# A change to a kernel

A Trainium2 kernel in raw Bass. Each change is traced through the code before it is run; then its result is given, and at the end why.

## The inputs

From the reference program:

~~~python
D_MODEL = 1024
BATCH = 1
SEQ = 256
DEPTH = 1
GRID_W = 64
D_MIX = D_MODEL
HEAD_DIM = 64
N_Q_HEADS = 8
N_KV_HEADS = 2
GQA_GROUP = N_Q_HEADS // N_KV_HEADS
ATTN_W = N_Q_HEADS * HEAD_DIM
KV_W = N_KV_HEADS * HEAD_DIM
LRU_W = D_MIX - ATTN_W
LRU_BLOCKS = 8
LRU_BW = LRU_W // LRU_BLOCKS
LRU_C = 8.0
CONV_W = 4
CONV_PAD_L = 2
ROPE_THETA = 10000.0
ROPE_HALF = HEAD_DIM // 2
Q_BLOCK = 128
N_EXPERTS = 32
TOP_K = 4
D_FF = D_MODEL
SWIGLU_ALPHA = 1.702
SWIGLU_LIMIT = 7.0
MOE_BLOCK = 256
NORM_EPS = 1e-5
IN_W = ATTN_W + 2 * KV_W + 2 * LRU_W
DEPTH_2 = 2
MEM_LEN = 256
N_EVEN = (DEPTH_2 + 1) // 2
N_ODD = DEPTH_2 // 2
EPS = 1e-6
A_HEADS = 4
A_WIDTH = D_MODEL // 2
HEAD_DIM_2 = A_WIDTH // A_HEADS
IDX_HEADS = 16
IDX_DIM = 64
TOPK_MAX = 256
ROPE_THETA_2 = 500000.0
POOL_WINDOWS = (2, 4, 8, 16)
B_WIDTH = D_MODEL - A_WIDTH
POOL_GROUP = B_WIDTH // len(POOL_WINDOWS)
AB_SIZES = (A_WIDTH, A_WIDTH, A_WIDTH, B_WIDTH, IDX_HEADS * IDX_DIM, IDX_HEADS, IDX_DIM)
C_HEADS = 4
def setup_inputs(seed=0):
    out = dict(first_inputs(seed))
    for name, value in second_inputs(seed + 1).items():
        if name != "x":
            out[name + "_2"] = value
    return out
def setup_inputs(seed=0):
    import zlib
    import numpy as np
    out = dict(_drawn_inputs(seed))
    spreads = {}
    factors = {'b_gate': 7.039,
     'b_up': 8.0,
     'b_down': 6.932,
     'norm_cross_2': 8.0,
     'norm_mem_2': 5.876,
     'a_q_norm_2': 8.0,
     'a_k_norm_2': 8.0,
     'conv_b_in_2': 5.544,
     'conv_dw_b_2': 3.117,
     'conv_ln_b_2': 6.406,
     'cross_q_norm_2': 8.0,
     'cross_k_norm_2': 8.0}
    for name, (base, spread) in spreads.items():
        noise = np.random.default_rng([zlib.crc32(name.encode()), seed]).standard_normal(out[name].shape)
        drawn = base * np.exp(spread * noise) if base else spread * noise
        out[name] = __import__('jax').numpy.asarray(drawn.astype(out[name].dtype))
    for name, factor in factors.items():
        out[name] = (out[name] * factor).astype(out[name].dtype)
    return out
~~~

## The kernel

This version passes the check below. Parts that the changes do not touch are left out, as marked.

~~~python
from contextlib import ExitStack
import numpy as np
import concourse.bass as bass
from concourse import mybir
F32 = mybir.dt.float32
I32 = mybir.dt.int32
ALU = mybir.AluOpType
ACT = mybir.ActivationFunctionType
AX = mybir.AxisListType.X
P = 128
T = 256
D = 1024
C = D // P
UNIT = 2048
RING = 12
E = 32
NARROW = 64
# ... lines 18 to 20 left out
NG = FF2 // 256
# ... lines 22 to 24 left out
IDX = 64
INDEX_BANKS = (0, 1, 6, 7)
ROUNDS = 64 // 8
FAR = -3.0e38
TAKEN = -3.4e38
# ... lines 30 to 38 stand in the diff
    AT[_name] = N_UNITS
    N_UNITS += _n
HELD = 8
EARLY = AT["w_out"]
assert EARLY % HELD == 0 and RING == 12
# ... lines 44 to 47 left out
def slot_of(u):
    return u % HELD if u < EARLY else (u - EARLY) % RING
def loads_of(u):
    if u < EARLY:
        return u // HELD + 1
    return (u - EARLY) // RING + 1 + (EARLY // HELD if slot_of(u) < HELD else 0)
# ... lines 54 to 75 left out
RES = {1: 0, 3: 1, 4: 2, 5: 3, 6: 4, 7: 5}
STATS = (0, 2, 3, 5, 7, 9, 11, 13)
DEVS = (0, 2, 4, 8, 10, 12, 14, 16)
SCALED = {0: 0, 2: 1, 3: 2, 4: 3, 5: 4, 6: 5, 7: 6}
UNSCALED = {2: 0, 3: 2, 4: 3, 5: 4, 6: 5, 7: 6}
def stat_bank(n):
# ... lines 82 to 89 stand in the diff
    def mark(self, ins):
        ins.then_inc(self.sem, 1)
        self.n += 1
    def settle(self):
        self.eng.wait_ge(self.sem, self.offset + self.n)
    def link(self, ins):
        self.mark(ins)
        self.settle()
def build(nc, x, mem, stream, vecs, tables, moe_b, b_down, w_router, b_router, mem_kv, out):
    with ExitStack() as ctx:
        def sb(name, shape, dt=F32):
            return ctx.enter_context(nc.sbuf_tensor(name, shape, dt))
        def sem(name):
            return ctx.enter_context(nc.semaphore(name))
        ring = sb("ring", [P, RING, UNIT])
        xT = sb("xT", [P, C, T])
        xn = sb("xn", [P, C, T])
        xg = sb("xg", [P, C, T])
        sq = sb("sq", [P, C, T])
# ... lines 109 to 114 left out
        tsq = sb("tsq", [P, 2, 512])
        tv = sb("tv", [P, 2, 512])
        prob = sb("prob", [P, 2, 2, T])
        pT = sb("pT", [P, 2, 2, T])
        std = sb("std", [P, 512])
        rinv = sb("rinv", [P, 512])
# ... lines 121 to 128 left out
        un = sb("un", [P, 2, T])
# ... lines 130 to 135 left out
        PS = [ctx.enter_context(nc.psum_tensor(f"bank{i}", [P, 512], F32)) for i in range(8)]
# ... lines 137 to 140 left out
        def reg(a, *shape, rows=P):
            n = int(np.prod(shape))
            v = B[0:rows, a:a + n]
            if len(shape) == 2:
                return v.rearrange("p (a b) -> p a b", a=shape[0])
            if len(shape) == 3:
                return v.rearrange("p (a b c) -> p a b c", a=shape[0], b=shape[1])
            return v
        def two(bank):
            return PS[bank][:, :].rearrange("p (a t) -> p a t", a=2)
        def over(ap, n):
            return ap.unsqueeze(1).broadcast_to((P, n, ap.shape[-1]))
# ... lines 153 to 165 left out
        def spare(t, a, *shape):
            v = t[:, :, :].rearrange("p a b -> p (a b)")[:, a:a + int(np.prod(shape))]
            return v.rearrange("p (a b) -> p a b", a=shape[0]) if len(shape) == 2 else v
# ... lines 169 to 177 left out
        G = reg(7680, 2, E + 1)
# ... lines 179 to 186 left out
        GT = reg(8192, T)
# ... lines 188 to 198 left out
        dv = reg(4640, 2, 512)
        up = reg(5664, 4, 272)
# ... lines 201 to 213 left out
        co = [reg(10240, 8, T), reg(2048, 8, T)]
        rmem = reg(12304, T)
        def held(i, a):
            return ring[:, HELD + i, :].rearrange("p (a b) -> p a b", a=a)
        memT = held(0, 8)
# ... lines 219 to 226 stand in the diff
        csg = reg(6400, 2, T)
        ON_PE = (7,)
# ... lines 229 to 236 left out
        kept = {8: (reg(0, UNIT),), 9: (reg(UNIT, UNIT),), 7: (reg(2 * UNIT, UNIT),),
                10: (flat4(prob), flat4(pT)), 11: (flat(tsq), flat(tv))}
        kept_count = 16 * sum(len(parts) for parts in kept.values())
        GATE_BANKS = (4, 5, 6, 7, 0, 1, 4, 5)
        hstd = [std[:, :], prob[:, 0, :, :].rearrange("p b t -> p (b t)"), prob[:, 1, 0, :]]
# ... lines 242 to 256 stand in the diff
            f_sig f_h conv_sig hp_ready diag_ready dwc_mm cross_ready hc_pe hc_dve lnsum_mm lnd_ready lnsq_ready
            lnstd_ready lnz_ready lnsig_ready yc_ready out_stored""".split()
        S = {n: sem(n) for n in names}
        moe_sem_names = """sel_ready selg_ready selT_mm selT_ready xa_mm xgt_ready xs_mm xs_ready y_mm y_ready
            y_zero y_half wscat_mm chain chain2
            g_mm g_ready u_mm u_ready tg_mm tu_mm sig_in sig_ready h_ready""".split()
# ... lines 263 to 265 left out
        block = ctx.enter_context(nc.Block())
        @block.sync
        def _(sp):
# ... lines 269 to 272 left out
            sp.dma_start(xT[:], x).then_inc(S["x_loaded"], 16)
            for u in range(HELD):
                if u == 2:
                    sp.dma_start(ring[:, HELD, :], mem).then_inc(S["mem_loaded"], 16)
# ... lines 277 to 401 left out
        def _(pe):
            def tile(u, t, n=P):
                return ring[:, slot_of(u), t * P:t * P + n]
            def await_unit(u):
                pe.wait_ge(landed[slot_of(u)], 16 * loads_of(u))
            def stationary(u, dst, rhs, ready=None, after=None):
                await_unit(u)
                for m in range(2):
                    for k in range(C):
                        if ready is not None and m == 0:
                            pe.wait_ge(ready[0], ready[1] + k // ready[2] + 1)
                        mm = pe.matmul(dst[:, m, :], tile(u, m * C + k), rhs[:, k, :], start=(k == 0),
                                       stop=(k == C - 1))
                        if after is not None and (m, k) in after:
                            after[m, k]()
                mm.then_inc(S["units_done"], 1)
            def gained(n):
                return S["xg_ready"], C * n, 1
            def normed(n):
                return S["xn_ready"], 4 * SCALED[n], 2
            def stat(n):
                pe.wait_ge(S["ssum_ready"], n + 1)
                for b in range(2):
                    for c in range(2):
                        mm = pe.matmul(PS[stat_bank(n)][:, b:b + 1], sq[:, c, b * P:(b + 1) * P], tb("ones")[:, 0:1],
                                       start=(c == 0), stop=(c == 1))
                if n == 2:
                    pe.wait_ge(S["unsum_ready"], 1)
                    for b in range(2):
                        mm = pe.matmul(PS[stat_bank(n)][:, 2 + b:3 + b], un[:, 0, b * P:(b + 1) * P],
                                       tb("ones")[:, 0:1], start=True, stop=True)
                mm.then_inc(S["stat_mm"], 1)
            def spread(n):
                pe.wait_ge(S["std_ready"], DEVS[n] + (4 if n == 2 else 2))
                for bank, src in ((4, nst), (7, nst2)) if n == 2 else ((stat_bank(n), nst),):
                    for b in range(2):
                        mm = pe.matmul(PS[bank][:, b * P:(b + 1) * P], src[:, b:b + 1].broadcast_to((P, P)),
                                       tb("ident"), start=True, stop=True)
                mm.then_inc(S["stat_mm"], 1)
            def first_unit(n, u, dst):
                stationary(u, dst, xg, gained(n), {(0, 7): lambda: stat(n), (1, 4): lambda: spread(n)})
# ... lines 443 to 668 left out
            def tokens_major(g):
# ... lines 670 to 675 left out
                mm.then_inc(S["tok_mm"], 1)
# ... lines 677 to 692 left out
            def gates_major():
                pe.wait_ge(S["lg_ready"], 3)
                for tk in range(2):
# ... lines 696 to 702 stand in the diff
                gates_major()
# ... lines 704 to 710 stand in the diff
                    mm = pe.matmul(bank[:, tk * P:(tk + 1) * P], selg[:, tk, :], tb("ident"), start=True,
                                   stop=True)
# ... lines 713 to 715 left out
            def pick_tokens(n, w):
                pe.wait_ge(M["sel_ready"], n + 1)
                for tk in range(2):
                    for h in range(2):
                        at = 512 * (h ^ w)
# ... lines 721 to 729 left out
            def scatter_halves(n, part):
                if part == 0:
                    pe.wait_ge(M["y_zero"], n + 1)
                for c in ((0, 4, 1, 5), (2, 6, 3, 7))[part]:
                    rows = slice(NARROW * (c // 4), NARROW * (c // 4 + 1))
# ... lines 735 to 739 left out
            def weights(e, j, kk, h):
                if isinstance(e, int) and j in kept:
                    at = D * kk + 512 * h
                    part = UNIT // len(kept[j])
# ... lines 744 to 840 left out
                def down(j, kk, h):
                    f = 2 * (j - 8) + kk
                    mm = pe.matmul(PS[6 + h][:, :], hT[f // 4][:, f % 4, :], weights(e, j, kk, h),
                                   start=(f == 0), stop=(f == C - 1))
                    if frees and kk == h == 0:
                        mm.then_inc(S["units_done"], 1)
                    return mm
# ... lines 848 to 954 left out
            for j in range(4):
# ... lines 956 to 967 left out
                else:
                    for i in range(4):
                        at = 4 * (j - 2) + i
# ... lines 971 to 988 left out
            await_unit(u)
            pe.wait_ge(S["pooled_ready"], 4)
# ... lines 991 to 993 left out
            def score2(a, bank):
                pe.wait_ge(S["dqn_ready"], 4)
# ... lines 996 to 1000 left out
            def output2(a, bank):
                h = a - 8
                for kb in range(2):
# ... lines 1004 to 1014 stand in the diff
            heads(8, 4, score2, output2, pooled_part)
            for j in range(4):
                part_linear(AT["ab_out"] + j, j, mix, (0, 1, 2, 3), False, (S["o_ready"], 9) if j == 0 else None)
            def cross(l):
                cq, c_o = AT[f"cq{l}"], AT[f"co{l}"]
# ... lines 1020 to 1051 left out
                score(first, two(2)).then_inc(S["score_mm"], 1)
                head_sum(4 * l + 2, PS[5])
                score(first + 1, two(3)).then_inc(S["score_mm"], 1)
# ... lines 1055 to 1060 left out
            def head_sum(p, bank):
                pe.wait_ge(S["cqsum_ready"], p + 1)
                for b in range(2):
                    at = T + 2 * (p % 4) + b
                    mm = pe.matmul(bank[:, at:at + 1], tsq[:, p % 2, b * P:(b + 1) * P],
                                   tb("ones")[:, 0:1], start=True, stop=True)
# ... lines 1067 to 1099 stand in the diff
                if j >= 4:
                    pe.wait_ge(S["hp_ready"], j - 3)
                if j == 0:
                    first_unit(5, AT["conv_in"], two(0))
# ... lines 1104 to 1108 left out
            for t in range(TAPS):
                pe.wait_ge(S["diag_ready"], t + 1)
                for h in range(2):
                    mm = pe.matmul(PS[4 + t % 2][halves[(h + t) % 2], 0:T], diag[halves[h], t % NDIAG, :],
                                   hp[halves[h], c, t:t + T], start=(t < 2), stop=(t == TAPS - 2),
                                   skip_group_check=True)
# ... lines 1115 to 1151 left out
                key_scales(1, 0, 4)
                key_scales(1, 1, 7)
# ... lines 1154 to 1160 stand in the diff
                wide_pass(e, e, True)
                pe.br(f"pe_kept{e}_done")
# ... lines 1163 to 1172 left out
        def _(act):
            chain = Chain(act, S["act_chain"])
            def f(out_, in_, fn, **kw):
                return act.activation(out_, in_, fn, **kw)
            def squares(n, j):
                if n == 0:
                    act.wait_ge(S["x_loaded"], 32)
                elif n == 2:
                    act.wait_ge(S["xmoe_ready"], j + 1)
                else:
                    act.wait_ge(S["res_ready"], 4 * RES[n] + j + 1)
                f(sq[:, 2 * j:2 * j + 2, :], xT[:, 2 * j:2 * j + 2, :], ACT.Square).then_inc(S["sq_ready"], 1)
            def deviation(n, eps):
                if n == 0:
                    act.wait_ge(S["vec_loaded"], 32)
                act.wait_ge(S["stat_mm"], STATS[n] + 1)
                f(nst[:, :], PS[stat_bank(n)][:, 0:2], ACT.Sqrt, scale=1.0 / D, bias=V(eps)).then_inc(S["std_ready"], 1)
            def copy_spread(n):
                act.wait_ge(S["stat_mm"], STATS[n] + 2)
                f(rb[:, :], PS[7 if n == 2 else stat_bank(n)][:, 0:T], ACT.Copy).then_inc(S["rb_ready"], 1)
            def norm(n, eps="eps6"):
                for j in range(4):
                    squares(n, j)
                deviation(n, eps)
                copy_spread(n)
# ... lines 1198 to 1326 left out
            for a in range(8):
# ... lines 1328 to 1335 left out
                if a % 2:
                    act.wait_ge(S["o_mm"], a + 1)
                    f(at1[:, a // 2, :], two(4)[:, 0, :], ACT.Copy).then_inc(S["o_ready"], 2)
            act.wait_ge(S["o_ready"], 8)
            f(sq[:, 0:4, :], at1[:, :, :], ACT.Square).then_inc(S["osq_ready"], 1)
# ... lines 1341 to 1346 left out
            for tk in range(2):
                last = f(exr[:, tk, :], lg[:, tk, 0:E], ACT.Exp, bias=gs[:, tk:tk + 1])
            last.then_inc(S["gex_ready"], 1)
            act.wait_ge(S["std_ready"], DEVS[1] + 2)
            for g in range(4):
                act.wait_ge(S["tok_mm"], g + 1)
                f(xtok[:, g // 2, 512 * (g % 2):512 * (g % 2) + 512], PS[6 + g % 2][:, :], ACT.Identity,
                  scale=nst[:, g // 2:g // 2 + 1])\
# ... lines 1355 to 1362 stand in the diff
                f(xgt, PS[4][:, :], ACT.Copy).then_inc(M["xgt_ready"], 1)
            def copy_xs(n):
                act.wait_ge(M["xs_mm"], nth(n, 0))
                f(xs[:, :, :], PS[5][:, :].rearrange("p (c n) -> p c n", c=4), ACT.Copy).then_inc(M["xs_ready"], 1)
            def widen_xs(n):
# ... lines 1368 to 1373 left out
                f(xw[:, 0:4, NARROW:WIDE], pb[:, :, NARROW:WIDE], ACT.Copy).then_inc(M["xs_ready"], 1)
            def selected(n, bank):
                act.wait_ge(M["selT_mm"], n + 1)
                f(selgT, bank[:, 0:T], ACT.Copy).then_inc(M["selT_ready"], 1)
            def halves(n):
                for kind in range(2):
                    name, dst = (("g", gA), ("u", uA))[kind]
                    act.wait_ge(M[f"{name}_mm"], nth(n, 0))
                    f(dst[0], PS[4 + kind][:, :], ACT.Copy).then_inc(M[f"{name}_ready"], 1)
# ... lines 1383 to 1463 left out
            for j in range(4):
                act.wait_ge(S["units_done"], AT["dk"] + j + 1)
                if j >= 2:
                    act.wait_ge(S["dstat_mm"], j - 1)
                f(tsq[:, j % 2, :], PS[2 + j % 2][:, :], ACT.Square).then_inc(S["dsq_ready"], 1)
                f(dqk[:, 2 * j:2 * j + 2, :], two(2 + j % 2), ACT.Identity, scale=V("ak" if j < 2 else "aq"))\
                    .then_inc(S["dqk_ready"], 1)
                for h in range(4 * j, 4 * j + 4):
                    relu(h)
                if j < 2:
                    act.wait_ge(S["dstat_mm"], j + 1)
                    if j:
                        act.wait_ge(S["dqn_ready"], 1)
                    f(std[:, :], PS[4][:, :], ACT.Sqrt, scale=1.0 / P, bias=V("eps6")).then_inc(S["dstd_ready"], 1)
            act.wait_ge(S["dstat_mm"], 4)
# ... lines 1479 to 1493 stand in the diff
                first = 12 + 4 * l
                def query(j):
                    p = 4 * l + j
                    if j == 0:
                        await_first(cross_norm(l))
# ... lines 1499 to 1505 left out
                    for c in range(2):
                        last = f(cqn[l][:, 2 * j + c, :], src[:, c, :], ACT.Identity,
                                 scale=V(f"cqg{l}", c))
                    last.then_inc(S["cq_raw"], 1)
# ... lines 1510 to 1520 left out
                f(rq[:, 0:6], PS[5][:, T:T + 6], ACT.Sqrt, scale=1.0 / T, bias=V("eps6")).then_inc(S["cqstd_ready"], 1)
                heads(first, 4, rq, lambda a: two(2 + a % 2),
# ... lines 1523 to 1540 stand in the diff
                f(diag[:, t % NDIAG, :], fold, ACT.Copy, scale=V("dw", ON_PE[0] * TAPS + t))\
                    .then_inc(S["diag_ready"], 1)
            for j in range(8):
                if j == 2:
                    chain.settle()
# ... lines 1546 to 1586 left out
        def _(dve):
# ... lines 1588 to 1590 left out
            def gains(n, j, gain):
                if n == 0:
                    dve.wait_ge(S["x_loaded"], 32)
                elif n == 2:
                    dve.wait_ge(S["xmoe_ready"], j + 1)
                else:
                    dve.wait_ge(S["res_ready"], 4 * RES[n] + j + 1)
                for c in (2 * j, 2 * j + 1):
                    g = gfm[:, c:c + 1] if n == 2 else V(gain, c)
                    ts(xg[:, c, :], xT[:, c, :], g, None, ALU.mult).then_inc(S["xg_ready"], 1)
            def add_squares(n, j):
                dve.wait_ge(S["sq_ready"], 4 * n + j + 1)
                settle()
                if j:
                    o = tt(sq[:, 0:2, :], sq[:, 0:2, :], sq[:, 2 * j:2 * j + 2, :], ALU.add)
                    if j < 3:
                        mark(o)
                    else:
                        o.then_inc(S["ssum_ready"], 1)
# ... lines 1610 to 1622 left out
            def normalize(n):
                dve.wait_ge(S["xg_ready"], C * n + C)
                dve.wait_ge(S["rb_ready"], SCALED[n] + 1)
                for j in range(4):
                    tt(xn[:, 2 * j:2 * j + 2, :], xg[:, 2 * j:2 * j + 2, :], over(rb[:, :], 2), ALU.mult)\
                        .then_inc(S["xn_ready"], 1)
            def scale_first(u, bank, dst, done):
                dve.wait_ge(S["units_done"], u + 1)
                tt(dst, two(bank), over(rb[:, :], 2), ALU.mult).then_inc(done, 1)
# ... lines 1632 to 1639 stand in the diff
                    gains(n, j, gain)
                    add_squares(n, j)
            def heads(first, count, scale, between=None, sparse=False, paired=False):
                def maxima(a):
                    dve.wait_ge(S["score_mm"], a + 1)
# ... lines 1645 to 1649 left out
                    if sparse:
                        src = tv[:, a % 2, :].rearrange("p (b t) -> p b t", b=2)
                        for b in range(2):
                            at = 2 * (a % 4) + b
# ... lines 1654 to 1658 left out
                    if scale is rq:
                        at = 2 * (a % 4)
# ... lines 1661 to 1873 left out
                def spread(v):
                    return v.unsqueeze(3).broadcast_to((P, 4, 1, WIDE) if wide else (P, 4, 2, NARROW))
                gb, ub = (PS[4 + w], PS[5 - w]) if wide else (PS[6], PS[7])
                g_, u_, s_ = ge[w], ue[w], (sg, gA[0])[w]
                def gate():
                    dve.wait_ge(M["tg_mm"], nth(n, w))
                    step.link(tt(cast(g_), cast(gb[:, :]), spread(bias[0]), ALU.add))
                    ts(g_, g_, 7.0, None, ALU.min).then_inc(M["sig_in"], 1)
# ... lines 1882 to 1988 left out
            def add_index(h):
                dve.wait_ge(S["relu_ready"], h + 1)
                for b in range(2):
# ... lines 1992 to 1994 left out
                    else:
                        if b == 0:
                            dve.wait_ge(S["relu_used"], h)
                        last = stt(to, src, iw[:, b, h:h + 1], to, ALU.mult, ALU.add)
                last.then_inc(S["relu_used"], 1)
            def turn_pair(j):
                pair = dqk[:, 2 * j:2 * j + 2, :]
# ... lines 2002 to 2011 left out
                last = tt(pair[low], straight, drot[j][low], ALU.add)
                if j < 2:
                    link(last)
                    last = tt(pair, pair, rinv[:, :].rearrange("p (a t) -> p a t", a=2), ALU.mult)
                last.then_inc(S["dqn_ready"], 1)
            for j in range(4):
                for h in range(4 * j, 4 * j + 4):
                    add_index(h)
                if j:
                    dve.wait_ge(S["dqn_ready"], j)
# ... lines 2022 to 2030 left out
            for rnd in range(ROUNDS):
                for b in range(2):
                    mark(dve.max(m8b[:, b, :], sc[:, b, 0:(b + 1) * P]))
                settle()
                for b in range(2):
# ... lines 2036 to 2042 stand in the diff
            link(tt(w2[:, 3:4, 15:272], w1[:, 3:4, 15:272], w1[:, 3:4, 7:264], ALU.add))
            rc = tb("rcount").rearrange("p (g t) -> p g t", g=4)
            for g in range(4):
                w = w2 if g % 2 else w1
                mark(tt(iqt[:, 0, 16 * g:16 * g + 16], w[:, g, 16:32], rc[:, g, :], ALU.mult))
                link(stt(iqt[:, 1, :], w[:, g, 16:272], 0.5 ** (g + 1), up[:, g, 16:272], ALU.mult, ALU.subtract))
                mark(dve.tensor_copy(w1[:, g, 16:256], iqt[:, 1, 16:256]))
                tt(w1[:, g, 0:16], iqt[:, 0, 16 * g:16 * g + 16], up[:, g, 16:32], ALU.subtract)\
                    .then_inc(S["pooled_ready"], 1)
                dve.wait_ge(S["pooled_ready"], g + 1)
            turn_pair(3)
            dve.wait_ge(S["dstd_ready"], 3)
# ... lines 2055 to 2061 left out
            def cross(l):
# ... lines 2063 to 2075 left out
                        query_scales(6, 8, 2)
                for j in range(3):
# ... lines 2078 to 2103 stand in the diff
            dve.wait_ge(S["pads_ready"], 9)
            def gated(j):
                dve.wait_ge(S["conv_sig"], j + 1)
                stt(hp[:, j, 30:30 + T], two(j % 4)[:, 0, :] if j else un[:, 0, :], V("cin_b", j), csg[:, j % 2, :], ALU.add, ALU.mult)\
# ... lines 2108 to 2111 left out
            last = {}
            for group in ((0, 1), (2, 3), (4, 5, 6)):
                for t in range(TAPS):
                    for c in group:
# ... lines 2116 to 2119 left out
                        else:
                            dve.wait_ge(S["dve_chain"], last[c])
# ... lines 2122 to 2136 left out
            for j in range(4):
                pair = hc[:, 2 * j:2 * j + 2, :]
# ... lines 2139 to 2156 left out
def stationary_units(w):
    n = w.shape[1] // 256
    return w.reshape(C, P, n, 2, P).transpose(2, 1, 3, 0, 4).reshape(n, P, UNIT)
def row_units(w):
    kk = UNIT // w.shape[1]
    n = w.shape[0] // (P * kk)
    return w.reshape(n, kk, P, w.shape[1]).transpose(0, 2, 1, 3).reshape(n, P, UNIT)
def lay_out_stream(a):
# ... lines 2165 to 2173 left out
    for kind, name in enumerate(("lru_wa", "lru_wi")):
# ... lines 2175 to 2200 left out
    put("conv_in", stationary_units(a["conv_w_in_2"][0].reshape(D, 2, C, P).transpose(0, 2, 1, 3)
                                    .reshape(D, 2 * D)))
    put("conv_out", stationary_units(a["conv_w_out_2"][0]))
    for l in range(2):
        put(f"ck{l}", stationary_units(a["cross_wk_2"][l]))
# ... lines 2206 to 2218 stand in the diff
    def put(name, m):
        v[:, VAT[name]:VAT[name] + m.shape[1]] = m
    for name, value in (("norm1", a["norm1_g"][0]), ("norm2", a["norm2_g"][0]), ("final", a["final_g"]),
                        ("mix0", a["norm_mix_2"][0]), ("mix1", a["norm_mix_2"][1]),
# ... lines 2223 to 2287 left out
    gate, up = (a[n][0].reshape(E, 2, 4, P) for n in ("b_gate", "b_up"))
# ... lines 2289 to 2308 left out
~~~

## The check

Each version is built for the chip and then run in the instruction-level simulator with its race detector on. The run must end, and the outputs must be finite and agree with the reference within bounds. A version can fail by a data race, a semaphore race, a deadlock, NaN or inf, wrong values, a read of memory that it has not written, or a refusal by the build. The simulator fills memory that was never written with NaN and refuses most reads of bytes that still belong to an earlier tile.

## Change 1, to the kernel above

~~~diff
--- before.py
+++ after.py
@@ -30,9 +30,9 @@
 PLAN = [("lru_x", 2), ("q", 2), ("lru_w", 1), ("lru_gate", 2), ("kv", 1), ("cv0", 4), ("ck0", 4),
         ("w_out", 4), ("moe", 12 * E),
         ("iqa", 2), ("ikiw", 1), ("iqb", 2), ("dk", 2), ("dq", 2), ("u", 2), ("dv", 2), ("pool", 1), ("ab_out", 4),
-        ("cq0", 4), ("co0", 4), ("ffn0", 3 * NG),
+        ("cq0", 4), ("co0", 4), ("ffn0", 3 * NG + 1),
         ("conv_in", 8), ("ck1", 4), ("cv1", 4), ("conv_out", 4),
-        ("cq1", 4), ("co1", 4), ("ffn1", 3 * NG)]
+        ("cq1", 4), ("co1", 4), ("ffn1", 3 * NG + 1)]
 AT = {}
 N_UNITS = 0
 for _name, _n in PLAN:
@@ -82,8 +82,11 @@
     return 4 if n == 1 else 6
 def cross_norm(l):
     return 3 + 3 * l
-def ffn_gate_unit(g):
-    return 3 * g - 1 if g else 0
+JOBS = 2 * NG - 2
+LINKED = JOBS + 12
+PARTS = (4, 4, 3)
+def halves_of(v):
+    return PARTS[v % 3]
 class Chain:
     def __init__(self, eng, sem, offset=0):
         self.eng, self.sem, self.offset, self.n = eng, sem, offset, 0
@@ -219,8 +222,24 @@
         kst = [held(1, 8), ckn[1]]
         vst = [held(2, 2), cvt[1]]
         memn = held(3, 8)
-        fh = [reg(512 * s, 2, T) for s in range(2)]
-        fs = [reg(1024 + 512 * s, 2, T) for s in range(2)]
+        fh = reg(0, 2 * NG, T)
+        fs = [reg(7680 + 512 * s, 2, T) for s in range(2)]
+        tx = [reg(5632 + 512 * i, 4, P) for i in range(4)]
+        job_sets = [reg(8704, 3, 512), reg(10240, 3, 512), spare(xg, 0, 3, 512), spare(sq, 0, 3, 512)]
+        down_sets = [reg(a, 3, 512) for a in (8704, 10240, 5632, 7168)]
+        copied = [reg(11776 + 256 * s, 2, P) for s in range(2)]
+        outer = [reg(12288 + P * s, P) for s in range(2)]
+        down_part = reg(11776, 5, P)
+        def quarter(t, kn):
+            return t[:, 0:kn * P].rearrange("p (k t) -> p k t", k=kn)
+        th_ = [[quarter(t, kn) for t in ts_] for kn, ts_ in zip(PARTS, (
+            (tsq[:, 0, :], tsq[:, 1, :], tv[:, 0, :]),
+            (tv[:, 1, :], prob[:, 0, :, :].rearrange("p b t -> p (b t)"), prob[:, 1, :, :].rearrange("p b t -> p (b t)")),
+            (pT[:, 0, :, :].rearrange("p b t -> p (b t)"), pT[:, 1, :, :].rearrange("p b t -> p (b t)"), rinv)))]
+        def hidden(p):
+            return fh[:, 8 * p:8 * p + 2 * PARTS[p], :]
+        def weight_set(i):
+            return job_sets[i % 4] if i < JOBS else down_sets[(i - JOBS) % 4]
         hp = reg(0, 8, 286)
         hc = reg(2304, 8, T)
         yc = reg(4352, 8, T)
@@ -242,15 +261,15 @@
         landed = [sem(f"landed{s}") for s in range(RING)]
         names = """x_loaded vec_loaded consts_loaded router_loaded mem_loaded bd_loaded pads_ready units_done
             sq_ready unsum_ready stat_mm std_ready xn_ready res_ready dve_chain act_chain
-            xg_ready ssum_ready rb_ready un_ready down_mm
+            xg_ready ssum_ready rb_ready un_ready wsum_ready tsum_ready quad_mm quad_copied comb_ready
             lam_exp lx_ready xc_ready qraw_ready qsq_ready vk_ready lgate_ready hstat_mm hstd_ready rot_mm
             qn_ready lru_mm lru_ev lgsq_ready m_ready mult_ready lru_ready
             score_mm nmax_ready exp_done probs_ready pT_mm pT_ready o_mm o_ready
             osq_ready ostat_mm ostd_ready mixed_ready cv_mm
             rout_mm lg_ready gex_ready mask_ready cnt_mm flag_ready tok_mm tok_ready
-            gt_mm gt_ready moe_mm xmoe_ready kept_loaded
+            moe_mm xmoe_ready kept_loaded
             iq_ready irot_in iqn_ready iw_ready iscore_mm relu_ready relu_used
-            dqk_ready dsq_ready dstat_mm dstd_ready drot_in dqn_ready dv_ready u_ready pooled_ready pool_mix
+            dqk_ready dsq_ready dstat_mm dstd_ready drot_in dqn_ready uv_ready pooled_ready
             msq_ready mstat_mm mstd_ready memn_ready ck_raw cksq_ready kstd_ready krec_ready kb_mm kn_ready
             cv_ready k_spilled v_spilled kv_back mem_back ksum_mm cq_raw cqsq_ready cqstat_mm cqstd_ready
             cksum_ready cqsum_ready
@@ -696,7 +715,7 @@
                     for r in range(P // E):
                         mm = pe.matmul(PS[7][E * r:E * (r + 1), tk * P:(tk + 1) * P], G[:, tk, 0:E], tb("ident"),
                                        start=True, stop=True)
-                mm.then_inc(S["gt_mm"], 1)
+                mm.then_inc(S["tok_mm"], 1)
             def first_tokens():
                 pe.wait_ge(S["tok_ready"], 4)
                 pick_tokens(0, 0)
@@ -704,7 +723,7 @@
                 preload((4, 5))
                 turn_tokens(0, 0)
                 preload((6, 7))
-                pe.wait_ge(S["gt_ready"], 1)
+                pe.wait_ge(S["tok_ready"], 5)
             def select_T(n, frees, bank):
                 pe.wait_ge(M["selg_ready"], n + 1)
                 for tk in range(2):
@@ -1004,11 +1023,11 @@
                     mm = pe.matmul(bank[:, 0, :], dv[:, kb, h * P:(h + 1) * P], pT[:, a % 2, kb, :],
                                    start=(kb == 0), stop=(kb == 1))
                 return mm
-            pe.wait_ge(S["dv_ready"], 2)
+            pe.wait_ge(S["uv_ready"], 4)
             def pooled_part(a):
                 j = a - 8
                 if j == 0:
-                    pe.wait_ge(S["pool_mix"], 4)
+                    pe.wait_ge(S["uv_ready"], 8)
                 elif j >= 2:
                     pe.wait_ge(S["nmax_ready"], a + 1)
                 part_linear(AT["ab_out"] + j, j, mix, (4, 5, 6, 7), True, None)
@@ -1067,33 +1086,76 @@
                 mm.then_inc(S["cqstat_mm"], 1)
             def ffn(l):
                 first, n = AT[f"ffn{l}"], cross_norm(l) + 1
-                at = [first]
-                for g in range(NG):
-                    for kind in range(2):
-                        bank = 4 + 2 * (g % 2) + kind
-                        if g >= 2:
-                            pe.wait_ge(S["f_h"], NG * l + g - 1)
-                        if g == kind == 0:
-                            first_unit(n, at[0], two(bank))
-                        else:
-                            stationary(at[0], two(bank), xn, normed(n) if g == 0 else None)
-                        at[0] += 1
-                    if g:
-                        down(l, g - 1, at)
-                down(l, NG - 1, at)
-            def down(l, g, at):
-                u = at[0]
-                at[0] += 1
-                await_unit(u)
-                pe.wait_ge(S["f_h"], NG * l + g + 1)
-                for m in range(C):
-                    for kk in range(2):
-                        mm = pe.matmul(PS[m // 2][:, (m % 2) * T:(m % 2 + 1) * T], tile(u, kk * C + m),
-                                       fh[g % 2][:, kk, :], start=(g == 0 and kk == 0 and m % 2 == 0),
-                                       stop=(g == NG - 1 and kk == 1), skip_group_check=True)
-                    if g == NG - 1 and m % 2 and m < C - 1:
-                        mm.then_inc(S["down_mm"], 1)
-                mm.then_inc(S["units_done"], 1)
+                def products(i, u, kn, x, sums, regions, names, opens=False, closes=False):
+                    ws = weight_set(i)
+                    old = {(k, t): x[:, kn * k:kn * (k + 1), P * t:P * (t + 1)] for k in range(2) for t in range(2)}
+                    weights_ = {"A11": 0, "A12": kn, "D": C, "A22": C + kn}
+                    use = {1: ("A11", old[0, 0]), 2: ("A12", old[1, 0]), 3: (2, old[1, 1]), 4: ("A22", sums[3]),
+                           5: (0, sums[0]), 6: (1, sums[1]), 7: ("D", sums[2])}
+                    for p in names:
+                        a, b = use[p]
+                        for k in range(kn):
+                            lhs = ws[:, a, k * P:(k + 1) * P] if isinstance(a, int) else tile(u, weights_[a] + k)
+                            mm = pe.matmul(regions[p], lhs, b[:, k, :], start=opens and p == names[0] and k == 0,
+                                           stop=closes and p == names[-1] and k == kn - 1, skip_group_check=True)
+                    return mm
+                def piece(bank, r):
+                    return PS[bank][:, r * P:(r + 1) * P]
+                stationary(first, two(4), xg, gained(n), {(0, 7): lambda: stat(n), (1, 4): lambda: spread(n)})
+                stationary(first + 1, two(5), xn, normed(n))
+                def job_bank(i):
+                    return 4 + (i + 2) % 4
+                def job_regions(i):
+                    return {p: piece(job_bank(i), r) for p, r in ((1, 0), (2, 0), (5, 1), (3, 1), (7, 2), (4, 2), (6, 3))}
+                def job_first(i):
+                    if i >= 2:
+                        pe.wait_ge(S["f_h"], NG * l + i // 2)
+                    else:
+                        pe.wait_ge(S["tsum_ready"], 4 * l + 1)
+                    pe.wait_ge(S["wsum_ready"], LINKED * l + i + 1)
+                    products(i, first + 2 + i, 4, xn, tx, job_regions(i), (1, 5, 7, 6), opens=True)\
+                        .then_inc(S["quad_mm"], 1)
+                def job_rest(i):
+                    pe.wait_ge(S["comb_ready"], JOBS * l + i + 1)
+                    products(i, first + 2 + i, 4, xn, tx, job_regions(i), (2, 3, 4), closes=True)\
+                        .then_inc(S["units_done"], 1)
+                def down_regions(j):
+                    x, y = 2 * j, 2 * j + 1
+                    at = {p: piece(x, r) for p, r in ((5, 0), (1, 1), (7, 2), (6, 3))}
+                    at.update({p: piece(y, r) for p, r in ((2, 0), (3, 1), (4, 2))})
+                    return at
+                def down(v, names):
+                    j, p = v // 3, v % 3
+                    b = th_[p]
+                    kn = PARTS[p]
+                    turned = hidden(p)[:, 0:kn, P:T]
+                    return products(JOBS + v, first + 2 * NG + v, kn, hidden(p), (turned, b[0], b[1], b[2]),
+                                    down_regions(j), names, opens=p == 0, closes=p == 2)
+                def down_first(v):
+                    if v < 3:
+                        pe.wait_ge(S["tsum_ready"], 4 * l + 2 + v)
+                    pe.wait_ge(S["wsum_ready"], LINKED * l + JOBS + v + 1)
+                    mm = down(v, (5, 1, 7, 6))
+                    if v % 3 == 2:
+                        mm.then_inc(S["quad_mm"], 1)
+                def down_rest(v):
+                    down(v, (2, 3, 4)).then_inc(S["units_done"], 1)
+                job_first(0)
+                for i in range(1, JOBS):
+                    job_first(i)
+                    job_rest(i - 1)
+                down_first(0)
+                down_first(1)
+                job_rest(JOBS - 1)
+                down_rest(0)
+                down_rest(1)
+                for v in range(2, 9):
+                    down_first(v)
+                    down_rest(v)
+                for v in range(9, 12):
+                    down_first(v)
+                for v in range(9, 12):
+                    down_rest(v)
             cross(0)
             ffn(0)
             for j in range(8):
@@ -1154,7 +1216,7 @@
             output_linear(AT["conv_out"], yc, (S["yc_ready"], 0, 1), spread_keys_again)
             cross(1)
             ffn(1)
-            assert AT["ffn1"] + 3 * NG == N_UNITS
+            assert AT["ffn1"] + 3 * NG + 1 == N_UNITS
             pe.br("pe_done")
             for e, here in kept_from:
                 pe.bass.switch_bb(f"pe_wide{e}", parent=here)
@@ -1355,8 +1417,8 @@
                     .then_inc(S["tok_ready"], 1)
             def first_tokens():
                 copy_picked(0, 0)
-                act.wait_ge(S["gt_mm"], 1)
-                f(GT[:, :], PS[7][:, 0:T], ACT.Copy).then_inc(S["gt_ready"], 1)
+                act.wait_ge(S["tok_mm"], 5)
+                f(GT[:, :], PS[7][:, 0:T], ACT.Copy).then_inc(S["tok_ready"], 1)
                 copy_xs(0)
             def copy_picked(n, w):
                 act.wait_ge(M["xa_mm"], nth(n, w))
@@ -1479,15 +1541,15 @@
             f(rq[:, :], PS[5][:, 0:8], ACT.Sqrt, scale=1.0 / P, bias=V("eps6")).then_inc(S["dstd_ready"], 1)
             for j in range(2):
                 act.wait_ge(S["units_done"], AT["u"] + j + 1)
-                f(up[:, 2 * j:2 * j + 2, 16:272], two(2 + j), ACT.Copy).then_inc(S["u_ready"], 1)
+                f(up[:, 2 * j:2 * j + 2, 16:272], two(2 + j), ACT.Copy).then_inc(S["uv_ready"], 1)
             act.wait_ge(S["units_done"], AT["dv"] + 2)
             for b in range(2):
-                f(dv[:, b, :], PS[6 + b][:, :], ACT.Copy).then_inc(S["dv_ready"], 1)
+                f(dv[:, b, :], PS[6 + b][:, :], ACT.Copy).then_inc(S["uv_ready"], 1)
             act.wait_ge(S["relu_used"], 16)
             act.wait_ge(S["units_done"], AT["pool"] + 1)
             for g in range(4):
                 f(mix[:, 4 + g, :], two(g // 2)[:, g % 2, :], ACT.Identity, scale=V("pool_scale", g))\
-                    .then_inc(S["pool_mix"], 1)
+                    .then_inc(S["uv_ready"], 1)
             heads(8, 4, 1.0, lambda a: tv[:, a % 2, :].rearrange("p (b t) -> p b t", b=2),
                   lambda a, bank: f(mix[:, a - 8, :], bank[:, 0, :], ACT.Copy))
             def cross(l):
@@ -1523,18 +1585,38 @@
                       lambda a, bank: f(co[l][:, 2 * (a - first):2 * (a - first) + 2, :], bank, ACT.Copy),
                       last_query, None, last_deviation)
             def ffn(l):
-                for g in range(NG):
+                def sigmoid(g):
                     if g == 0:
                         await_first(cross_norm(l) + 1)
                     else:
-                        act.wait_ge(S["units_done"], AT[f"ffn{l}"] + ffn_gate_unit(g) + 1)
+                        act.wait_ge(S["units_done"], AT[f"ffn{l}"] + 2 * g + 1)
                     f(fs[g % 2][:, :, :], two(4 + 2 * (g % 2)) if g else un[:, :, :], ACT.Sigmoid)\
                         .then_inc(S["f_sig"], 1)
+                def copy_products(i):
+                    act.wait_ge(S["quad_mm"], (JOBS + 4) * l + i + 1)
+                    if i < JOBS:
+                        dst, bank = copied[i % 2], 4 + (i + 2) % 4
+                    else:
+                        dst, bank = down_part[:, 0:2, :], 2 * (i - JOBS)
+                        if i > JOBS:
+                            act.wait_ge(S["res_ready"], 4 * RES[cross_norm(l) + 1] + 4 + i - JOBS)
+                    f(dst, PS[bank][:, 0:2 * P].rearrange("p (a t) -> p a t", a=2), ACT.Copy)\
+                        .then_inc(S["quad_copied"], 1)
+                sigmoid(0)
+                for i in range(JOBS):
+                    copy_products(i)
+                    if i % 2:
+                        sigmoid((i + 1) // 2)
+                for j in range(4):
+                    copy_products(JOBS + j)
+                    if l == 0:
+                        squares(5, j)
             norm(3)
             cross(0)
             norm(4)
             ffn(0)
-            norm(5)
+            deviation(5, "eps6")
+            copy_spread(5)
             for h in range(2):
                 chain.mark(f(fold[64 * h:64 * (h + 1), :], tb("ident")[64 * h:64 * (h + 1), 64 * h:64 * (h + 1)], ACT.Copy))
             def tap(t):
@@ -1632,8 +1714,62 @@
             def norm(n, gain, u, bank):
                 rescale(n)
                 scale_first(u, bank, un[:, :, :], S["un_ready"])
-            def residual(first, n, gain):
+            def weight_sums(l, i):
+                kn = 4 if i < JOBS else halves_of(i - JOBS)
+                u = AT[f"ffn{l}"] + (2 + i if i < JOBS else 2 * NG + i - JOBS)
+                slot = slot_of(u)
+                dve.wait_ge(landed[slot], 16 * loads_of(u))
+                if JOBS <= i < JOBS + 4:
+                    dve.wait_ge(S["units_done"], AT[f"ffn{l}"] + 2 + JOBS - (3, 2, 0, 0)[i - JOBS])
+                elif i >= 4:
+                    dve.wait_ge(S["units_done"], u - 3)
+                elif i:
+                    dve.wait_ge(S["units_done"], AT[f"ffn{l}"] + 1)
+                def block(t):
+                    return ring[:, slot, t * P:(t + kn) * P]
+                a11, a12, a21, a22 = block(0), block(kn), block(C), block(C + kn)
+                s1, s2, s4 = (weight_set(i)[:, r, 0:kn * P] for r in range(3))
+                mark(tt(s1, a21, a22, ALU.add))
+                link(tt(a21, a21, a11, ALU.subtract))
+                link(tt(s2, s1, a11, ALU.subtract))
+                tt(s4, a12, s2, ALU.subtract).then_inc(S["wsum_ready"], 1)
+            def token_sums(x, kn, t1, t2, t3, t4):
+                b11, b12 = x[:, 0:kn, 0:P], x[:, 0:kn, P:T]
+                b21, b22 = x[:, kn:2 * kn, 0:P], x[:, kn:2 * kn, P:T]
+                mark(tt(t3, b12, b22, ALU.subtract))
+                link(tt(t1, b12, b11, ALU.subtract))
+                link(tt(t2, b22, t1, ALU.subtract))
+                tt(t4, b21, t2, ALU.subtract).then_inc(S["tsum_ready"], 1)
+            def combine(l, i):
+                bank = PS[4 + (i + 2) % 4]
+                dve.wait_ge(S["quad_copied"], (JOBS + 4) * l + i + 1)
+                p1, p5, u_ = copied[i % 2][:, 0, :], copied[i % 2][:, 1, :], outer[i % 2]
+                link(tt(u_, bank[:, 3 * P:4 * P], p1, ALU.add))
+                mid = bank[:, P:3 * P].rearrange("p (a t) -> p a t", a=2)
+                link(tt(mid, mid, over(u_, 2), ALU.add))
+                tt(bank[:, 3 * P:4 * P], bank[:, 2 * P:3 * P], p5, ALU.add).then_inc(S["comb_ready"], 1)
+            def combine_down(l, j):
+                bank = PS[2 * j]
+                dve.wait_ge(S["quad_copied"], (JOBS + 4) * l + JOBS + j + 1)
+                p5, p1, mid, last = down_part[:, 0, :], down_part[:, 1, :], down_part[:, 2:4, :], down_part[:, 4, :]
+                link(tt(last, bank[:, 3 * P:4 * P], p1, ALU.add))
+                pair = bank[:, :].rearrange("p (a r t) -> p a r t", a=2, r=2)[:, :, 0, :]
+                link(tt(mid, pair, over(last, 2), ALU.add))
+                link(tt(last, down_part[:, 3, :], p5, ALU.add))
+                whole = xT[:, 2 * j:2 * j + 2, :].rearrange("p a t -> p (a t)")
+                mark(tt(whole, whole, down_part[:, 1:5, :].rearrange("p a t -> p (a t)"), ALU.add))
+            def finish_down(l, j):
+                dve.wait_ge(S["units_done"], AT[f"ffn{l}"] + 2 * NG + 3 * j + 3)
+                settle()
+                part = xT[:, 2 * j:2 * j + 2, :].rearrange("p a t -> p (a t)")[:, 0:3 * P]
+                tt(part, PS[2 * j + 1][:, 0:3 * P], part, ALU.add).then_inc(S["res_ready"], 1)
+                if l == 0:
+                    gains(5, j, "mix1")
+                    add_squares(5, j)
+            def residual(first, n, gain, between=None):
                 for j in range(4):
+                    if between and j == 2:
+                        between()
                     dve.wait_ge(S["units_done"], first + j + 1)
                     tt(xT[:, 2 * j:2 * j + 2, :], two(j), xT[:, 2 * j:2 * j + 2, :], ALU.add)\
                         .then_inc(S["res_ready"], 1)
@@ -2036,7 +2172,7 @@
                     seen = sc[:, b, 0:(b + 1) * P]
                     mark(dve.match_replace(seen, m8b[:, b, :], seen, TAKEN))
                 settle()
-            dve.wait_ge(S["u_ready"], 2)
+            dve.wait_ge(S["uv_ready"], 2)
             link(tt(w1[:, :, 1:272], up[:, :, 1:272], up[:, :, 0:271], ALU.add))
             link(tt(w2[:, 1:4, 3:272], w1[:, 1:4, 3:272], w1[:, 1:4, 1:270], ALU.add))
             link(tt(w1[:, 2:4, 7:272], w2[:, 2:4, 7:272], w2[:, 2:4, 3:268], ALU.add))
@@ -2078,26 +2214,51 @@
                     add_query(j)
                 query_scales(0, 6, 1)
                 heads(first, 4, rq, last_scale)
-                residual(AT[f"co{l}"], cross_norm(l) + 1, f"ffn{l}")
+                def first_weights():
+                    dve.wait_ge(S["score_mm"], first + 4)
+                    weight_sums(l, 0)
+                residual(AT[f"co{l}"], cross_norm(l) + 1, f"ffn{l}", first_weights)
                 norm(cross_norm(l) + 1, f"ffn{l}", AT[f"ffn{l}"], 4)
             def ffn(l):
-                for g in range(NG):
-                    n = NG * l + g
-                    dve.wait_ge(S["f_sig"], n + 1)
-                    gb, ub = two(4 + 2 * (g % 2)) if g else un[:, :, :], two(5 + 2 * (g % 2))
+                def gate(g):
+                    dve.wait_ge(S["f_sig"], NG * l + g + 1)
+                    gb = two(4 + 2 * (g % 2)) if g else un[:, :, :]
                     link(tt(fs[g % 2][:, :, :], gb, fs[g % 2][:, :, :], ALU.mult))
-                    dve.wait_ge(S["units_done"], AT[f"ffn{l}"] + ffn_gate_unit(g) + 2)
-                    tt(fh[g % 2][:, :, :], ub, fs[g % 2][:, :, :], ALU.mult).then_inc(S["f_h"], 1)
+                def up(g):
+                    dve.wait_ge(S["units_done"], AT[f"ffn{l}"] + 2 * g + 2)
+                    tt(fh[:, 2 * g:2 * g + 2, :], two(5 + 2 * (g % 2)), fs[g % 2][:, :, :], ALU.mult)\
+                        .then_inc(S["f_h"], 1)
+                def hidden_sums(p):
+                    kn = PARTS[p]
+                    dve.wait_ge(S["f_h"], NG * l + (4, 8, NG)[p])
+                    token_sums(hidden(p), kn, hidden(p)[:, 0:kn, P:T], *th_[p])
+                dve.wait_ge(S["xn_ready"], 4 * SCALED[cross_norm(l) + 1] + 4)
+                token_sums(xn, 4, *tx)
+                weight_sums(l, 1)
+                gate(0)
+                up(0)
+                for i in range(JOBS):
+                    combine(l, i)
+                    weight_sums(l, i + 2)
+                    if i % 2:
+                        gate((i + 1) // 2)
+                    elif i:
+                        up(i // 2)
+                        if i in (8, 16):
+                            hidden_sums(i // 8 - 1)
+                up(NG - 1)
+                hidden_sums(2)
+                weight_sums(l, JOBS + 2)
+                weight_sums(l, JOBS + 3)
                 for j in range(4):
+                    combine_down(l, j)
                     if j < 3:
-                        dve.wait_ge(S["down_mm"], 3 * l + j + 1)
-                    else:
-                        dve.wait_ge(S["units_done"], AT[f"ffn{l}"] + 3 * NG)
-                    tt(xT[:, 2 * j:2 * j + 2, :], two(j), xT[:, 2 * j:2 * j + 2, :], ALU.add)\
-                        .then_inc(S["res_ready"], 1)
-                    if l == 0:
-                        gains(5, j, "mix1")
-                        add_squares(5, j)
+                        weight_sums(l, JOBS + 3 * j + 4)
+                    finish_down(l, j)
+                    if j < 3:
+                        weight_sums(l, JOBS + 3 * j + 5)
+                    if j < 2:
+                        weight_sums(l, JOBS + 3 * j + 6)
             cross(0)
             ffn(0)
             norm(5, "mix1", AT["conv_in"], 0)
@@ -2206,13 +2367,14 @@
         put(f"cv{l}", row_units(a["cross_wv_2"][l]))
         put(f"cq{l}", stationary_units(a["cross_wq_2"][l]))
         put(f"co{l}", stationary_units(a["cross_wo_2"][l]))
-        f = s[AT[f"ffn{l}"]:AT[f"ffn{l}"] + 3 * NG]
+        f = s[AT[f"ffn{l}"]:AT[f"ffn{l}"] + 3 * NG + 1]
         g, u = (stationary_units(a[n][l]) for n in ("ffn_w_gate_2", "ffn_w_up_2"))
-        d = row_units(a["ffn_w_down_2"][l])
-        for i in range(NG):
-            f[ffn_gate_unit(i)] = g[i]
-            f[ffn_gate_unit(i) + 1] = u[i]
-            f[min(3 * i + 4, 3 * NG - 1)] = d[i]
+        f[0:2 * NG:2], f[1:2 * NG:2] = g, u
+        for p in range(3):
+            rows = np.zeros((D, D), np.float32)
+            part = a["ffn_w_down_2"][l][D * p:D * (p + 1)]
+            rows[:len(part)] = part
+            f[2 * NG + p::3] = stationary_units(rows)
     return s
 def lay_out_vectors(a):
     v = np.zeros((P, NV), np.float32)
~~~

### Trace

1. Hunks in order.
   - PLAN: each ffn grows from 3\*NG to 3\*NG+1 units.
   - Constants: JOBS, LINKED and PARTS replace `ffn_gate_unit`.
   - Buffers: `fh` becomes 2\*NG chunks. `fs` moves. `tx`, `job_sets`, `down_sets`, `copied`, `outer`, `down_part` and `th_` are new.
   - Semaphores: six names go; wsum, tsum, quad_mm, quad_copied and comb arrive; `uv_ready` merges three names, and gt folds into tok.
   - PE, ACT and DVE ffn: rewritten as seven-product block multiplication.
   - `residual`: gains a hook. Host packing: the down matrix becomes stationary units.

2. Sizes. PARTS (4,4,3) cover 2\*11=22 chunks, so NG is 11 if they cover the hidden width. JOBS=20, LINKED=32, units 22+12=34=3\*11+1. `f[22+p::3]` has four places and `stationary_units(rows)` gives four. Part 2 has 768 rows, six chunks, and `weights_` uses offset kn=3, as does `block(kn)`.

3. Region B, in columns: fh 0..5632, tx 5632..7680, fs 7680..8704, sets 8704..11776, copied ..12288, outer ..12544. The known `rmem` ends at 12560, so B is large enough. Its overlap with `outer` matters only if rmem lives past the memory norm; those lines are left out.

4. Algebra. D=A21-A11, s1=A21+A22, s2=s1-A11, s4=A12-s2; t1=B12-B11, t2=B22-t1, t3=B12-B22, t4=B21-t2. Both signs in product 7 flip, so it is (A11-A21)(B22-B12). `combine` forms U=P6+P1, region 1=P5+U, region 2=P7+U, region 3=region 2+P5. Then P2, P3 and P4 add into regions 0, 1 and 2. These are the four correct blocks.

5. Does accumulation survive the DVE rewrite? `start=opens and p == names[0] and k == 0` clears the bank once, then all four regions are written and their bits set. The Trainium skill states that Vector writes leave those bits alone, so `job_rest` adds to the DVE values. Hardware allows a synchronised mid-group read, and every DVE operation has one PSUM input.

6. Does `down` have the same layout? The x bank holds P5,P1,P7,P6 and the y bank P2,P3,P4, each started at p==0 on its own first product. `combine_down` takes regions 0 and 2 as `pair`, giving U+P5 and U+P7; `down_part[:, 1:5]` is P1,U4,U3,U3+P5. `finish_down` adds y's first 3P columns. Correct.

7. In-place t1. For hidden parts t1 overwrites B12. t3 reads B12 earlier on DVE, and t2 and t4 do not read it. PE uses B11, B21, B22 and `turned`, never the old B12. Likewise a21 becomes D after s1 read it, and the ring slot's next load must follow units_done (SP lines left out).

8. PSUM banks, jobs. Job 0 uses bank 6, where stat and spread also wrote. It waits `tsum_ready 4l+1`, which follows xn_ready and hence rb_ready. Job 2 uses bank 4 after f_h>=1 (up(0), with scale_first earlier on DVE). Job 4 reuses bank 6 after f_h>=2. Job 19 uses bank 5 and waits f_h>=9, from up(8) at i=16. Each is freed by the right reader.

9. First trips. PE: first(0), first(1), rest(0), first(2), rest(1). DVE: ws0 in residual, ws1, gate(0), up(0), combine(0), ws2, combine(1), ws3, gate(1). sigmoid(1) needs units first+3, i.e. rest(0). At i=2, ws4 needs first+3 and up(1) needs first+4, which rest(1) supplies. No cycle.

10. Reuse of `copied`. ACT copy i follows first(i), which PE issues after rest(i-2), and that waited comb_ready for combine(i-2). Closed. For fs: sigmoid(g) follows job 2g-2, whose f_h wait covers up(g-2).

11. Handover to down. Set 8704 was last read by job 16, unit first+18; ws20 waits first+19. ws21 waits first+20 for job 17. ws22 and ws23 wait first+22, freeing tx; fs is freed by `hidden_sums(2)` waiting f_h for NG. down_first(0) and (1) need tsum 2 and 3 (i=8, i=16) and ws21 (i=19), all ahead of up(10), so rest(19) is reached. It then allows up(10), the fourth tsum and down_first(2).

12. Down trips. After ws23: combine_down(0), ws24 (needs v0 done), finish(0) (first+25, v2), ws25, ws26. Middle: combine_down(1) needs v5's ws25, already made; ws27, finish(1), ws28, ws29. combine_down(2) needs ws28. ws30, finish(2) at first+31, ws31. Then first(9..11), combine_down(3), finish(3) at first+34. The sum order is 0..31, matching PE's counts. No deadlock.

13. `down_part` overlaps `copied` and `outer`. ACT's first down copy follows v=2, which needs tsum 4l+4, after combine(19). Later copies wait `4*RES+4+j`: for l=0, 13 at j=1, equal to finish_down(0). Squares(5,0) also waits 13. `finish_down` settles, so the marked read has ended.

14. Sets in xg and sq. ws2 and ws3 wait first+1, so PE's xg product and stat are over; normalize was followed by the xn_ready wait. Their last users, jobs 18 and 19, finish before gains and squares for norm 5. Nothing is left open there.

15. Do the merged semaphores confuse waits? tok_mm: four tokens, then gates_major, called after tok_ready>=4; GT then raises tok_ready to 5. uv_ready rises only on ACT: u 1-2, dv 3-4, pool 5-8, matching the waits 2, 4 and 8.

16. Early ws0 writes 8704..10240 during residual, after score_mm first+4. co[0] begins at 10240 and co[1] is at 2048..4096. The places of ckn, cqn, cvt and the return of memory are left out; nothing printed puts a live one under the larger `fh`.

17. th_ buffers tsq, tv, prob, pT and rinv are attention scratch, written only after the cross residual. All three views hold kn\*128 columns, at most 512. Every quarter fits.

18. Weighing. No fault appears in the printed lines. The riskiest new access is `down_sets` and `down_part` over live job buffers; `first + 2 + JOBS - (3, 2, 0, 0)`, the f_h wait of `hidden_sums(2)` and the tsum wait of down_first(2) close it. Hidden residents of B remain the main doubt. The forecast is a pass.

Verdict before the run: it passes the check (chance of passing: 77 in 100).

### Result

The version passed the check. It also gave the right result on a Trainium2 chip.

## Why change 1 passed

A near version failed with a data race:

~~~text
RaceCondition: Single-core race (core 0)
READ(xn) without proper synchronization with prior op WRITE(xn) which is DVE instruction #859, but this READ is only synchronized with DVE instructions through #858.
Prior Instruction I-10460 : DVE TensorTensor wait:S[rb_ready]>=4 out=[dt.float32@xn_set:[[2048, 128], [1, 512]]] in=[dt.float32@xg_set:[[2048, 128], [1, 512]], dt.float32@rb_set:[[256, 128], [0, 2], [1, 256]]] op=AluOpType.mult  update:S[xn_ready]++1
[cut]
~~~

From that version to this one:

~~~diff
--- before.py
+++ after.py
@@ -1610,9 +1610,12 @@
                 for j in range(4):
                     copy_products(JOBS + j)
+                    if l == 0:
+                        squares(5, j)
             norm(3)
             cross(0)
             norm(4)
             ffn(0)
-            norm(5)
+            deviation(5, "eps6")
+            copy_spread(5)
             for h in range(2):
                 chain.mark(f(fold[64 * h:64 * (h + 1), :], tb("ident")[64 * h:64 * (h + 1), 64 * h:64 * (h + 1)], ACT.Copy))
@@ -1718,5 +1721,5 @@
                 dve.wait_ge(landed[slot], 16 * loads_of(u))
                 if JOBS <= i < JOBS + 4:
-                    dve.wait_ge(S["units_done"], AT[f"ffn{l}"] + 2 + (JOBS, JOBS, JOBS, JOBS)[i - JOBS] - (2, 1, 0, 0)[i - JOBS])
+                    dve.wait_ge(S["units_done"], AT[f"ffn{l}"] + 2 + JOBS - (3, 2, 0, 0)[i - JOBS])
                 elif i >= 4:
                     dve.wait_ge(S["units_done"], u - 3)
@@ -2230,4 +2233,5 @@
                     dve.wait_ge(S["f_h"], NG * l + (4, 8, NG)[p])
                     token_sums(hidden(p), kn, hidden(p)[:, 0:kn, P:T], *th_[p])
+                dve.wait_ge(S["xn_ready"], 4 * SCALED[cross_norm(l) + 1] + 4)
                 token_sums(xn, 4, *tx)
                 weight_sums(l, 1)
~~~

The easiest break is inside DVE's own queue. `normalize` writes `xn` in four `tt` instructions that raise `xn_ready`. Soon afterwards `token_sums(xn, 4, *tx)` reads the same tile on the same engine.

The Trainium skill's VectorE page says the DRAIN does not make a same-engine read after write safe, so queue order closes nothing. What closes it is `dve.wait_ge(S["xn_ready"], 4 * SCALED[cross_norm(l) + 1] + 4)`. For `l` = 0 the norm is 4 and `SCALED[4]` is 3, so it waits for 16, the last of the four writes. For `l` = 1 the norm is 7, `SCALED[7]` is 6, and it waits for 28.

The near version lacked that line. Its message names a DVE `TensorTensor` write of `xn` from `xg` and `rb`, with `rb_ready` >= 4, which is `normalize(4)`. The cut message does not name the reader; it is likely the first subtraction of `token_sums`, which reads `xn`.

PE's route is closed as well: `job_first` waits on `tsum_ready`, raised after these reads. The two other differing hunks do not supply this wait.

The trace in hindsight. The forecast was right. Steps 4 to 14 carried it: recounting the signs, job banks, set reuse and unit counts gives the same values, for example `f_h` >= 9 for job 19 and `res_ready` 13 at the second down copy.

The gap is the near fault. Step 14 cites the `xn_ready` wait, but only to free `xg`. No step asks whether `token_sums` may read `xn` just after DVE wrote it. Step 8 uses the same chain for a bank only.

Steps 3, 7 and 16 leaned on left-out lines: the life of `rmem`, the SP loads, and the places of `ckn`, `cqn` and `cvt`. The simulator's pass settles those overlaps for its check; the chip's right result agrees on the values.

To carry over. When a change adds a DVE instruction that reads a tile which DVE itself has just written, find the semaphore wait or the explicit drain that covers the last of those writes, since neither queue order nor the DRAIN after every DVE op makes the read safe.
